# A change to a kernel

A Trainium2 kernel in raw Bass. Each change is traced through the code before it is run; then its result is given, and at the end why.

## The inputs

From the reference program:

~~~python
D_MODEL = 1024
BATCH = 1
SEQ = 1024
DEPTH = 1
CHUNK = 64
HEAD_DIM = 64
ATT_HEADS = (D_MODEL // 2) // HEAD_DIM
ATT_KV_HEADS = ATT_HEADS // 4
ATT_GROUP = ATT_HEADS // ATT_KV_HEADS
WINDOW = 128
WINDOW_CHUNKS = WINDOW // CHUNK
RWKV_HEADS = (D_MODEL // 2) // HEAD_DIM
ATT_WIDTH = ATT_HEADS * HEAD_DIM
KV_WIDTH = ATT_KV_HEADS * HEAD_DIM
RWKV_WIDTH = RWKV_HEADS * HEAD_DIM
MIX_WIDTH = ATT_WIDTH + RWKV_WIDTH
DECAY_LORA = 64
AAA_LORA = 64
GATE_LORA = 128
ATT_PROJ = ATT_WIDTH + 2 * KV_WIDTH
RWKV_PROJ = 3 * RWKV_WIDTH + DECAY_LORA + AAA_LORA + GATE_LORA
IN_PROJ = ATT_PROJ + RWKV_PROJ
ATT_SPLITS = [ATT_WIDTH, ATT_WIDTH + KV_WIDTH]
RWKV_SPLITS = [RWKV_WIDTH, 2 * RWKV_WIDTH, 3 * RWKV_WIDTH,
               3 * RWKV_WIDTH + DECAY_LORA, 3 * RWKV_WIDTH + DECAY_LORA + AAA_LORA]
D_FF = 2816
CONV_WIDTH = 3
NORM_EPS = 1e-6
GN_EPS = HEAD_DIM * 1e-5
kernel_name = "hymba_swa_sink_rwkv7_convglu_sandwich"
_drawn_inputs = setup_inputs
def setup_inputs(seed: int = 0) -> dict:
    key = jax.random.key(seed)
    ks = jax.random.split(key, 24)
    L = DEPTH
    nrm = lambda k, shape, scale: jax.random.normal(k, shape, jnp.float32) * scale
    gain = lambda k, n: 1.0 + nrm(k, (L, n), 0.02)
    return {
        "x": nrm(ks[0], (BATCH, SEQ, D_MODEL), 1.0),
        "norm_mix_pre": gain(ks[1], D_MODEL),
        "w_in": nrm(ks[2], (L, D_MODEL, IN_PROJ), D_MODEL ** -0.5),
        "attn_sinks": nrm(ks[3], (L, ATT_HEADS), 0.5),
        "rwkv_mu": jax.random.uniform(ks[4], (L, RWKV_PROJ), jnp.float32, 0.0, 1.0),
        "rwkv_w0": jax.random.uniform(ks[5], (L, RWKV_WIDTH), jnp.float32, -5.0, 1.0),
        "rwkv_w_w2": nrm(ks[6], (L, DECAY_LORA, RWKV_WIDTH), DECAY_LORA ** -0.5),
        "rwkv_a0": nrm(ks[7], (L, RWKV_WIDTH), 0.1),
        "rwkv_w_a2": nrm(ks[8], (L, AAA_LORA, RWKV_WIDTH), AAA_LORA ** -0.5),
        "rwkv_w_g2": nrm(ks[9], (L, GATE_LORA, RWKV_WIDTH), GATE_LORA ** -0.5),
        "rwkv_k_k": 0.85 + nrm(ks[10], (L, RWKV_WIDTH), 0.05),
        "rwkv_k_a": 1.0 + nrm(ks[11], (L, RWKV_WIDTH), 0.05),
        "rwkv_r_k": nrm(ks[12], (L, RWKV_HEADS, HEAD_DIM), 0.1),
        "rwkv_ln_w": gain(ks[13], RWKV_WIDTH),
        "rwkv_ln_b": nrm(ks[14], (L, RWKV_WIDTH), 0.01),
        "w_out": nrm(ks[15], (L, MIX_WIDTH, D_MODEL), MIX_WIDTH ** -0.5),
        "norm_mix_post": gain(ks[16], D_MODEL),
        "norm_ffn_pre": gain(ks[17], D_MODEL),
        "ffn_w_up": nrm(ks[18], (L, D_MODEL, 2 * D_FF), D_MODEL ** -0.5),
        "ffn_conv_w": nrm(ks[19], (L, CONV_WIDTH, 2 * D_FF), CONV_WIDTH ** -0.5),
        "ffn_conv_b": nrm(ks[20], (L, 2 * D_FF), 0.01),
        "ffn_w_down": nrm(ks[21], (L, D_FF, D_MODEL), D_FF ** -0.5),
        "norm_ffn_post": gain(ks[22], D_MODEL),
    }
def setup_inputs(seed=0):
    import zlib
    import numpy as np
    out = dict(_drawn_inputs(seed))
    spreads = {}
    factors = {'attn_sinks': 3.284,
     'rwkv_ln_w': 3.805,
     'rwkv_ln_b': 7.996,
     'norm_mix_post': 3.477,
     'norm_ffn_pre': 3.439,
     'ffn_conv_b': 6.858,
     'norm_ffn_post': 4.904}
    for name, (base, spread) in spreads.items():
        noise = np.random.default_rng([zlib.crc32(name.encode()), seed]).standard_normal(out[name].shape)
        drawn = base * np.exp(spread * noise) if base else spread * noise
        out[name] = __import__('jax').numpy.asarray(drawn.astype(out[name].dtype))
    for name, factor in factors.items():
        out[name] = (out[name] * factor).astype(out[name].dtype)
    return out
~~~

## The kernel

This version passes the check below. Parts that the changes do not touch are left out, as marked.

~~~python
from contextlib import ExitStack
import numpy as np
import concourse.bass as bass
from concourse import mybir
P = 128
D, SEQ, HALF, FF = 1024, 1024, 512, 2816
HALVES, NT = SEQ // HALF, HALF // P
KT = D // P
CH, HD, HEADS, NP = 64, 64, 8, 4
PJ = FF // P
WIN = 3 * CH
LEVELS = (1, 2, 4, 8, 16, 32)
RAWS, SPLITS = 4, 2
DECAY = float(np.exp(-0.5))
EPS, GN_EPS = 1e-6, HD * 1e-5
# ... lines 16 to 22 left out
class Steps:
# ... lines 24 to 26 left out
    def after(self, name, it=0):
        return self.base + self.names.index(name) + 1 + it * len(self.names)
    def end(self):
        return self.base + len(self.names) * self.times
    def step(self, name):
        assert self.names[self.at % len(self.names)] == name, (self.names[self.at % len(self.names)], name)
        self.at += 1
        return 1
# ... lines 35 to 37 left out
    vec = ["ms", "rstd", "xs0"] + [n for i in range(NT) for n in ([f"xs{i + 1}"] if i < 3 else []) + [f"lo{i}_0", f"lo{i}_1"]]
# ... lines 39 to 41 left out
def loop_steps(more, gated):
    g0, g1, g2 = gate_steps(gated)
    lv = [[f"Y{v}_0", f"Y{v}_1"] for v in range(7)]
    tt = [[f"TT{v}_0", f"TT{v}_1"] for v in range(7)]
# ... lines 46 to 58 left out
    vec = (["RT", "wend", "G0", "G1", "Y1_0", "TT1_0", "Y1_1", "TT1_1", "sb0", "sb1", "MKA0", "mx0", "mx1"]
           + lv[2] + ["sb2"] + tt[2] + ["mx2", "sb3", "mx3", "m", "nm", "sd", "MKA1"] + g0
           + lv[3] + ["MRB0"] + tt[3] + g1 + lv[4] + ["MRB1"] + tt[4] + lv[5] + ["MRK0"] + tt[5] + g2 + ["MRK1", "den", "rden"]
           + lv[6] + tt[6] + (["Lp"] if more else []) + ["bon", "Ha", "PV"]
           + (["AN", "BT", "KT", "Vst"] if more else []) + ["Hb"])
    pool = ["RK", "tab", "Wa"] + (["glw", "glb", "gbv", "gg"] if gated else []) + ["BV", "Wb"] + (["KP", "BP"] if more else [])
    return pe, act, vec, pool
def plan(sems):
    npe, nact, nvec = norm_steps()
    units = [f"u{u}" for u in range(20)]
# ... lines 69 to 71 left out
    phases = {
        "norm": (npe, nact + first, nvec, [], 1),
        "rkv": (units[:4], both, shift, units[:4], 3),
        "lora": (units[:4], both, shift[:8] + [f"kr{p}" for p in range(NP)], units[:4], 1),
        "q": (units[:4] + ["ss", "vt"] + [f"{k}{p}" for p in range(NP) for k in "wa"] + [f"bc{p}" for p in range(NP)],
              ["s0", "e0", "th", "sg", "s1", "e1", "sq0", "sq1", "e2", "sq2", "sq3", "e3", "root"]
# ... lines 78 to 80 left out
              units[:4] + ["zp"], 1),
        "prep": ([], ["E", "Ei", "Ep", "qs", "kw"], ["Lp", "AN", "BT", "KT", "Vst", "scan1", "scan2", "scan3"],
                 ["KP", "BP"], 1),
        "mix_first": (*loop_steps(True, False), 1),
        "mix": (*loop_steps(True, True), NT - 2),
        "mix_end": (*loop_steps(False, True), 1),
        "gate": (["gp"] + [f"tr_{n}" for n in TURNS],
                 ["gb", "hi_a0", "gsq", "hi_a1"] + first + ["groot"] + [f"hi_{n}" for n in TURNS[2:]],
# ... lines 89 to 98 stand in the diff
               units[:4], PJ // 2),
        "down0": (units[:11], [f"s{u}" for u in range(11)] + ["f0", "f1"], ["f2", "f3"], units[:11], 1),
        "down1": (units[:11], [f"s{u}" for u in range(9)] + ["f0", "f1"], ["f2", "f3"], units[:11], 1),
        "last": ([], [f"sq{i}" for i in range(NT)] + ["root"],
                 ["ms", "rstd"] + [f"{k}{i}" for i in range(NT) for k in ("m", "y")], [], 1),
    }
    base = dict(pe=0, act=0, vec=4, pool=3)
    s11 = phases["down0"][1]
    early = {"norm": ([], [], [], [], 1),
             "down0": (units[:5] + [n for i in range(NT) for n in [f"tr{i}_0", f"tr{i}_1", f"u{5 + i}"]] + units[9:11],
                       s11[:3] + ["sq0", "sq1", s11[3], "sq2", "sq3", s11[4], "root"]
                       + [n for i in range(NT) for n in (s11[5 + i], f"hi{i}_0", f"hi{i}_1")] + s11[9:],
                       nvec + ["f2", "f3"], units[:11], 1),
             "down1": (units[:11], s11, ["f2", "f3"], units[:11], 1)}
    halves = []
    for hf in range(HALVES):
        half = {}
        for name, row in phases.items():
            if name == "norm" and hf:
# ... lines 118 to 127 left out
def build(nc, a, out):
    with ExitStack() as ctx:
# ... lines 130 to 140 left out
        bank = [ctx.enter_context(nc.psum_tensor(f"bank{b}", [P, 512], F32)) for b in range(8)]
# ... lines 142 to 153 left out
        gain = sb("gain", [P, D])
        small = sb("small", [P, 64])
# ... lines 156 to 162 left out
        xhi = sb("xhi", [P, KT, HALF], F32R)
        xlo = sb("xlo", [P, KT, HALF], F32R)
# ... lines 165 to 187 left out
        sq = [sb(f"sq{p}", [P, HALF]) for p in range(NP)]
# ... lines 189 to 213 left out
        hres = sb("hres", [P, NT, D])
        fo_at = cursor[0]
        cr = [[sb(f"cr{n}{m}", [P, 2 + HALF]) for m in range(2)] for n in range(2)]
        cc = [[sb(f"cc{n}{m}", [P, HALF]) for m in range(2)] for n in range(2)]
        gl = sb("gl", [P, HALF])
        endF = cursor[0]
# ... lines 220 to 225 stand in the diff
        sems = {e: sem(f"{e}_steps") for e in ("pe", "act", "vec", "pool")}
        const_in, mix_in = sem("const_in"), sem("mix_in")
        w_in_ = [sem(f"w_raw{n}") for n in range(RAWS)]
        x_in, gain_in, h_in, y_out = sem("x_in"), sem("gain_in"), sem("h_in"), sem("y_out")
        halves, order = plan(sems)
        pe_steps, act_steps, vec_steps, pool_steps = (sems[n] for n in ("pe", "act", "vec", "pool"))
        def after(hf, phase, eng, name, it=0):
            return halves[hf][phase][eng].after(name, it)
# ... lines 234 to 243 left out
        class Pass:
            def __init__(self, hf, ph, it=0):
                self.steps, self.it = halves[hf][ph]["vec"], it
                self.step = self.steps.step
            def after(self, name):
                return self.steps.after(name, self.it)
        def begin(e, hf, phase, me):
            steps = halves[hf][phase]
            if hf or phase != "norm":
                e.wait_ge(pe_steps, steps["pe"].base)
                e.wait_ge(act_steps, steps["act"].base)
            e.wait_ge(vec_steps, steps["vec"].base)
            e.wait_ge(pool_steps, steps["pool"].base)
# ... lines 257 to 266 left out
        for hf in range(HALVES):
# ... lines 268 to 271 left out
        def landed(hf, ph, u, it=0):
# ... lines 273 to 303 left out
        def split_lo(e, hf, ph, u, it):
            e.wait_ge(act_steps, hi_done(hf, ph, u, it))
            e.tensor_tensor(wlo[u % SPLITS][:], raw[u % RAWS][:], whi[u % SPLITS][:].bitcast(F32),
                            ALU.subtract).then_inc(pool_steps, halves[hf][ph]["pool"].step(f"u{u}"))
        block = ctx.enter_context(nc.Block())
        @block.sync
        def _(e):
            for dst, src in ((par, "par"), (cst, "cst")):
                e.dma_start(dst[:], a[src]).then_inc(const_in, 16)
            def load(hf, ph, u, it, src, dst=None):
                used = slot_before(hf, ph, u, it, RAWS)
                if used:
                    e.wait_ge(pool_steps, after(used[0], used[1], "pool", f"u{used[2]}", used[3]))
# ... lines 317 to 322 left out
            def x_tiles(hf):
                for i in range(NT):
                    e.dma_start(xr[:, i, :], xrow[:, hf * NT + i, :]).then_inc(x_in, 16)
                e.dma_start(gain[:], a["g_mix_pre"]).then_inc(gain_in, 16)
# ... lines 327 to 331 left out
            for hf in range(HALVES):
# ... lines 333 to 338 left out
                before = halves[hf - 1]["last"] if hf else halves[hf]["norm"]
                e.wait_ge(pe_steps, before["pe"].end())
                e.wait_ge(act_steps, before["act"].end())
                e.wait_ge(vec_steps, before["vec"].end())
# ... lines 343 to 349 left out
                e.wait_ge(act_steps, after(hf, "mix_end", "act", "Y"))
                e.wait_ge(vec_steps, after(hf, "mix_end", "vec", "Hb"))
                e.wait_ge(sems["pe"], halves[hf]["mix_end"]["pe"].end())
                e.dma_start(gain[:], a["g_mix_post"]).then_inc(gain_in, 16)
                for u in range(8):
                    if u == 6:
# ... lines 356 to 371 stand in the diff
                for n in range(2):
                    for u in range(11):
                        if u == 5 and n == 0 and hf + 1 < HALVES:
                            e.wait_ge(vec_steps, halves[hf]["up"]["vec"].end())
                            e.wait_ge(act_steps, halves[hf]["up"]["act"].end())
                            x_tiles(hf + 1)
                        if u == 5 and n == 1:
                            e.wait_ge(vec_steps, halves[hf]["down0"]["vec"].end())
                            e.dma_start(gain[:], a["g_ffn_post"]).then_inc(gain_in, 16)
                        load(hf, f"down{n}", u, 0, wd[:, 2 * u:2 * u + 2, 512 * n:512 * n + 512], r2[u % RAWS])
                if hf + 1 < HALVES:
                    first_units(hf + 1)
                    e.wait_ge(pe_steps, halves[hf]["down1"]["pe"].end())
                for i in range(NT):
                    e.wait_ge(vec_steps, after(hf, "last", "vec", f"y{i}"))
                    e.dma_start(yrow[:, hf * NT + i, :], hres[:, i, :]).then_inc(y_out, 16)
            e.wait_ge(y_out, 16 * NT * HALVES)
        @block.tensor
        def _(e):
# ... lines 391 to 395 left out
            def norm_tile(hf, ph, i, src):
                e.wait_ge(vec_steps, after(hf, ph, "vec", f"xs{i}"))
                for b in range(2):
                    if i >= 2:
                        e.wait_ge(vec_steps, after(hf, ph, "vec", f"lo{i - 2}_{b}"))
                    turn(hf, ph, f"tr{i}_{b}", bank[2 * (i % 2) + b], [src[:, i, P * k:P * k + P] for k in range(4 * b, 4 * b + 4)])
            def columns(hf, ph, u, it, dst):
                e.wait_ge(pool_steps, after(hf, ph, "pool", f"u{u}", it))
                hi = whi[u % SPLITS][:].rearrange("p (k n) -> p k n", k=KT)
                lo = wlo[u % SPLITS][:].rearrange("p (k n) -> p k n", k=KT)
# ... lines 406 to 410 left out
            def rows(hf, ph, u, it, lhs_hi, lhs_lo, k0, banks, first_k, last_k):
                e.wait_ge(pool_steps, after(hf, ph, "pool", f"u{u}", it))
                hi = whi[u % SPLITS][:].rearrange("p (k n) -> p k n", k=2)
                lo = wlo[u % SPLITS][:].rearrange("p (k n) -> p k n", k=2)
# ... lines 415 to 422 left out
            def lora_tiles(hf):
                ph = "q"
                st = halves[hf][ph]["pe"]
                e.wait_ge(act_steps, after(hf, ph, "act", "sq3"))
                for p in range(NP):
                    m = e.matmul(bank[6][0:8, :], ones8[:, p, :], sq[p][:], start=p == 0, stop=p == NP - 1)
                m.then_inc(pe_steps, st.step("ss"))
# ... lines 430 to 627 left out
            for hf in range(HALVES):
                if hf == 0:
                    begin(e, hf, "norm", "pe")
                    for i in range(NT):
                        norm_tile(hf, "norm", i, xr)
                    e.wait_ge(vec_steps, after(hf, "norm", "vec", "lo3_1"))
                else:
                    e.wait_ge(vec_steps, after(hf - 1, "down0", "vec", "lo3_1"))
# ... lines 636 to 648 left out
                begin(e, hf, "mix_first", "pe")
# ... lines 650 to 653 left out
                begin(e, hf, "gate", "pe")
                st = halves[hf]["gate"]["pe"]
                e.matmul(bank[7][:], sg[:, P * (NT - 1):P * NT], wg2[:], start=True, stop=True).then_inc(pe_steps, st.step("gp"))
                for n, name in enumerate(TURNS):
                    i = n % NT
                    if n >= NT:
                        e.wait_ge(vec_steps, after(hf, "gate", "vec", f"lo_a{i}"))
                    if name == "y3":
                        e.wait_ge(pool_steps, after(hf, "gate", "pool", "gg"))
                    turn(hf, "gate", f"tr_{name}", bank[i], [(rows_y if n >= NT else rows_a)[:, i, P * k:P * k + P] for k in range(4)])
                begin(e, hf, "out", "pe")
# ... lines 665 to 673 stand in the diff
                        e.wait_ge(act_steps, after(hf, "up", "act", f"e{'gv'[u % 2]}{u // 2}", g - 1))
                        columns(hf, "up", u, g, bank[u])
                e.wait_ge(vec_steps, after(hf, "up", "vec", "lo1", PJ // 2 - 2))
                for n in range(2):
                    if n:
                        e.wait_ge(act_steps, after(hf, "down0", "act", "f1"))
                        e.wait_ge(vec_steps, after(hf, "down0", "vec", "f3"))
                    for u in range(11):
                        if u == 10 and n == 0:
                            e.wait_ge(vec_steps, after(hf, "up", "vec", "lo1", PJ // 2 - 1))
                        if n == 0 and hf + 1 < HALVES and 5 <= u < 9:
                            norm_tile(hf, "down0", u - 5, xr)
                        rows(hf, f"down{n}", u, 0, ghi, glo, 2 * u, bank[4:8], 0, PJ - 1)
        @block.scalar
        def _(e):
            e.wait_ge(const_in, 32)
            def square(hf, ph, i, src, junk=jk):
                if i:
                    e.wait_ge(act_steps, after(hf, ph, "act", f"sq{i - 1}"))
                e.activation(junk[:], src[:, i, :], ACT.Square, accum_out=small[:, i:i + 1]).then_inc(act_steps, halves[hf][ph]["act"].step(f"sq{i}"))
            def root(hf, ph):
                e.wait_ge(vec_steps, after(hf, ph, "vec", "ms"))
                e.activation(small[:, 8:12], small[:, 4:8], ACT.Sqrt).then_inc(act_steps, halves[hf][ph]["act"].step("root"))
            def columns_hi(hf, ph, i):
                for b in range(2):
                    e.wait_ge(pe_steps, after(hf, ph, "pe", f"tr{i}_{b}"))
                    e.activation(xhi[:, 4 * b:4 * b + 4, P * i:P * i + P],
                                 bank[2 * (i % 2) + b][:].rearrange("p (k n) -> p k n", k=4), ACT.Copy).then_inc(act_steps, halves[hf][ph]["act"].step(f"hi{i}_{b}"))
            def ready(hf, ph, t):
# ... lines 703 to 706 left out
                if ph != "prep":
                    e.wait_ge(vec_steps, after(hf, ph, "vec", "wend", it))
                    e.wait_ge(pool_steps, tile_counts(hf, ph, t - 1)[1]("pool", "BP"))
# ... lines 710 to 715 left out
            def mix_tile(hf, ph, t):
# ... lines 717 to 732 left out
                def ex(h):
                    act(f"ex{h}", pr[:, h, CH:2 * P], scb[:, h, :], ACT.Exp, bias=den8[:, 1, h:h + 1],
                        accum_out=den8[:, 3, h:h + 1])
# ... lines 736 to 738 left out
                e.wait_ge(pool_steps, last("pool", "BV"))
# ... lines 740 to 780 left out
            for hf in range(HALVES):
# ... lines 782 to 821 left out
                def squares(p):
                    k_p = rkv[:, 1, :, P * p:P * p + P]
                    e.activation(sq[p][:].rearrange("p (t n) -> p t n", t=NT), k_p, ACT.Square,
                                 scale=par[:, KK_ + p:KK_ + p + 1]).then_inc(act_steps, st.step(f"sq{p}"))
# ... lines 826 to 838 left out
                e.wait_ge(pe_steps, after(hf, "q", "pe", "ss"))
                e.activation(rn[:, 0, :], bank[6][0:8, :], ACT.Sqrt).then_inc(act_steps, st.step("root"))
                for p in range(NP):
                    for nm, dst_, off, b in (("w", sig, W0, 4), ("a", av, A0, 5)):
                        e.wait_ge(pe_steps, after(hf, "q", "pe", f"{nm}{p}"))
                        e.activation(dst_[:, :, P * p:P * p + P],
                                     bank[b][:].rearrange("p (t n) -> p t n", t=NT), ACT.Sigmoid,
                                     bias=par[:, off + p:off + p + 1]).then_inc(act_steps, st.step(f"{nm}_{p}"))
# ... lines 847 to 855 left out
                begin(e, hf, "gate", "act")
                st = halves[hf]["gate"]["act"]
                def hi(name):
                    n = TURNS.index(name)
                    b, i = n // NT, n % NT
                    e.wait_ge(pe_steps, after(hf, "gate", "pe", f"tr_{name}"))
                    e.activation(xhi[:, 4 * b:4 * b + 4, P * i:P * i + P],
                                 bank[i][:].rearrange("p (k n) -> p k n", k=4), ACT.Copy).then_inc(act_steps, st.step(f"hi_{name}"))
                e.wait_ge(pe_steps, after(hf, "gate", "pe", "gp"))
                e.activation(gb[:], bank[7][:], ACT.Copy).then_inc(act_steps, st.step("gb"))
                hi("a0")
                e.wait_ge(vec_steps, after(hf, "gate", "vec", "gyc"))
                e.activation(gsq[:], gyn[:], ACT.Square).then_inc(act_steps, st.step("gsq"))
                hi("a1")
                for u in range(2):
                    split_hi(e, hf, "out", u, 0, st, f"s{u}")
                e.wait_ge(vec_steps, after(hf, "gate", "vec", "gvar"))
                e.activation(den8[:, 7, :], den8[:, 6, :], ACT.Sqrt).then_inc(act_steps, st.step("groot"))
                for name in TURNS[2:]:
# ... lines 875 to 880 stand in the diff
                        split_hi(e, hf, "up", u - 6, 0, st, f"s{u}")
# ... lines 882 to 897 stand in the diff
                    for u in range(4):
                        n, m, k = u // 2, u % 2, "gv"[u % 2]
                        if u < 2:
                            split_hi(e, hf, "up", u + 2, g, st, f"s{u}")
                        elif last:
                            split_hi(e, hf, "down0", u - 2, 0, st, f"s{u}")
                        else:
                            split_hi(e, hf, "up", u - 2, g + 1, st, f"s{u}")
                        e.wait_ge(pe_steps, after(hf, "up", "pe", f"u{u}", g))
                        e.wait_ge(vec_steps, after(hf, "up", "vec", f"k{k}{n}", g - 1))
                        e.activation(cr[n][m][:, 2:2 + HALF], bank[u][:], ACT.Copy).then_inc(act_steps, st.step(f"e{k}{n}"))
                        if m:
                            e.wait_ge(vec_steps, after(hf, "up", "vec", f"0g{n}", g))
                            e.wait_ge(vec_steps, after(hf, "up", "vec", f"m{1 - n}", g if n else g - 1))
# ... lines 912 to 915 left out
                for n in range(2):
                    ph = f"down{n}"
                    st = halves[hf][ph]["act"]
                    for u in range(11):
# ... lines 920 to 925 left out
                        if n == 0 and hf + 1 < HALVES:
                            if u in (2, 3):
                                e.wait_ge(x_in, 16 * NT * (hf + 2))
                                e.wait_ge(pe_steps, halves[hf]["up"]["pe"].end())
                                square(hf, ph, 2 * u - 4, xr)
                                square(hf, ph, 2 * u - 3, xr)
                            elif u == NT:
                                root(hf, ph)
                            elif 0 <= u - NT - 1 < NT:
                                columns_hi(hf, ph, u - NT - 1)
# ... lines 936 to 938 left out
                begin(e, hf, "last", "act")
                for i in range(NT):
                    square(hf, "last", i, fo, fj)
                root(hf, "last")
        @block.vector
        def _(e):
            for n, cell in enumerate((shcar[:], cvcar[:], vA[:, 0, :], H[0][:])):
                e.memset(cell, 0.0).then_inc(sems["vec"], 1)
            e.wait_ge(const_in, 32)
            def rstd(v, hf, ph):
                e.wait_ge(act_steps, after(hf, ph, "act", "sq3"))
                e.tensor_scalar(small[:, 4:8], small[:, 0:4], 1.0 / D, EPS, ALU.mult, ALU.add).then_inc(vec_steps, v.step("ms"))
# ... lines 951 to 956 stand in the diff
                def scaled(i):
                    e.scalar_tensor_tensor(dst[:, i, :], src[:, i, :], small[:, 12 + i:13 + i], gain[:], ALU.mult, ALU.mult).then_inc(vec_steps, v.step(f"xs{i}"))
                scaled(0)
# ... lines 960 to 969 stand in the diff
                e.wait_ge(act_steps, copied)
                e.wait_ge(vec_steps, v.after(f"b{n}"))
                e.tensor_tensor(shd[:], s[:, 0:HALF], s[:, 1:1 + HALF], ALU.subtract).then_inc(vec_steps, v.step(f"d{n}"))
                e.wait_ge(vec_steps, v.after(f"d{n}"))
                x, y = shd[:], s[:, 1:1 + HALF]
                if four:
                    x, y = (z.rearrange("p (t n) -> p t n", t=NT) for z in (x, y))
                e.scalar_tensor_tensor(dst, x, mu, y, ALU.mult, ALU.add).then_inc(vec_steps, v.step(f"s{n}"))
                e.tensor_copy(car, s[:, HALF:HALF + 1]).then_inc(vec_steps, v.step(f"c{n}"))
            def ready(hf, ph, t, part=2):
                v = Pass(hf, ph, tile_pass(ph, t - 1))
                def tile(x):
                    return x[:, bass.ds(t, 1), :].rearrange("p a d -> p (a d)")
                if part != 1:
                    e.tensor_tensor(Lp[:], tile(L), tile(sig), ALU.subtract).then_inc(vec_steps, v.step("Lp"))
                if part != 0:
                    e.wait_ge(act_steps, after(hf, ph, "act", "Ep", v.it))
                    e.scalar_tensor_tensor(AN[:], tile(kk), -1.0, Ep[:], ALU.mult, ALU.mult).then_inc(vec_steps, v.step("AN"))
                    e.tensor_tensor(BT[:], tile(av), Ei[:], ALU.mult).then_inc(vec_steps, v.step("BT"))
                    e.tensor_tensor(KTl[:], tile(rkv[:, 1]), Ei[:], ALU.mult).then_inc(vec_steps, v.step("KT"))
                    e.tensor_copy(Vst[:], tile(rkv[:, 2])).then_inc(vec_steps, v.step("Vst"))
            def centre(v, t):
                rows = rows_y[:, bass.ds(t, 1), :].rearrange("p a (h n) -> p (a h) n", h=HEADS)
                e.tensor_reduce(den8[:, 8, :], rows, AX, ALU.add).then_inc(vec_steps, v.step("gsum"))
                e.wait_ge(vec_steps, v.after("gsum"))
                e.tensor_scalar(den8[:, 8, :], den8[:, 8, :], 1.0 / HD, None, ALU.mult).then_inc(vec_steps, v.step("gmean"))
                e.wait_ge(vec_steps, v.after("gmean"))
                e.tensor_tensor(gyn[:].rearrange("p (h n) -> p h n", h=HEADS), rows,
                                den8[:, 8, :].unsqueeze(2).to_broadcast([P, HEADS, HD]), ALU.subtract).then_inc(vec_steps, v.step("gyc"))
            def variance(v, squared):
                e.wait_ge(act_steps, squared)
                e.tensor_reduce(den8[:, 6, :], gsq[:].rearrange("p (h n) -> p h n", h=HEADS), AX, ALU.add).then_inc(vec_steps, v.step("gssq"))
                e.wait_ge(vec_steps, v.after("gssq"))
                e.tensor_scalar(den8[:, 6, :], den8[:, 6, :], 1.0 / HD, GN_EPS, ALU.mult, ALU.add).then_inc(vec_steps, v.step("gvar"))
            def scale(v, root):
                e.wait_ge(act_steps, root)
                e.reciprocal(den8[:, 8, :], den8[:, 7, :]).then_inc(vec_steps, v.step("grstd"))
                e.wait_ge(vec_steps, v.after("grstd"))
                g8 = gyn[:].rearrange("p (h n) -> p h n", h=HEADS)
                e.tensor_tensor(g8, g8, den8[:, 8, :].unsqueeze(2).to_broadcast([P, HEADS, HD]), ALU.mult).then_inc(vec_steps, v.step("gyn"))
            def mix_tile(hf, ph, t):
# ... lines 1011 to 1018 left out
                def masked(name, dst, odd, b, mask, src=None):
                    e.wait_ge(pe_steps, done("pe", name))
                    e.tensor_tensor(dst[:, odd], four(b[:]), over(mask), ALU.mult).then_inc(vec_steps, v.step(name))
                def scores(j):
                    h2 = slice(4 * (j % 2) + 2 * (j // 2), 4 * (j % 2) + 2 * (j // 2) + 2)
                    e.wait_ge(pe_steps, done("pe", f"sc{j}"))
                    e.tensor_tensor(scb[:, h2, :], bank[6 + j % 2][:, 0:2 * WIN].rearrange("p (a n) -> p a n", a=2), table[:, h2, :], ALU.add).then_inc(vec_steps, v.step(f"sb{j}"))
                def highest(j):
                    h2 = slice(4 * (j % 2) + 2 * (j // 2), 4 * (j % 2) + 2 * (j // 2) + 2)
                    e.wait_ge(vec_steps, v.after(f"sb{j}"))
                    e.tensor_reduce(den8[:, 0, h2], scb[:, h2, :], AX, ALU.max).then_inc(vec_steps, v.step(f"mx{j}"))
# ... lines 1030 to 1032 left out
                def TT(lv):
                    for odd in range(2):
                        e.wait_ge(pe_steps, done("pe", f"TT{lv}_{odd}"))
                        e.tensor_tensor(Tt[:, odd], four(bank[4 + odd][:]), Tt[:, odd], ALU.add).then_inc(vec_steps, v.step(f"TT{lv}_{odd}"))
                e.wait_ge(pe_steps, last("pe", "YU"))
                e.tensor_tensor(RT[:], tile(rkv[:, 0]), E[:], ALU.mult).then_inc(vec_steps, v.step("RT"))
                e.wait_ge(pool_steps, last("pool", "Wb"))
# ... lines 1040 to 1042 left out
                e.wait_ge(pool_steps, last("pool", "BV"))
                for odd in range(2):
                    masked(f"Y1_{odd}", Yb, odd, bank[4 + odd], level[0])
                    e.wait_ge(vec_steps, v.after(f"Y1_{odd}"))
                    e.tensor_tensor(Tt[:, odd], Yb[:, odd], over(ident), ALU.add).then_inc(vec_steps, v.step(f"TT1_{odd}"))
# ... lines 1048 to 1092 left out
                for c in range(2):
# ... lines 1094 to 1097 left out
                    e.tensor_tensor(H[1 - c][:], HW[:], b[:, 0:NP * HD].rearrange("p (a n) -> p a n", a=NP), ALU.add).then_inc(vec_steps, v.step("H" + nm))
                    if c == 0:
                        e.wait_ge(pe_steps, done("pe", "PV"))
                        e.wait_ge(vec_steps, v.after("rden"))
                        e.tensor_tensor(rows_a[:, bass.ds(t, 1), :].rearrange("p a (h n) -> p (a h) n", h=HEADS), bank[6][:].rearrange("p (h n) -> p h n", h=HEADS),
                                        den8[:, 0, :].unsqueeze(2).to_broadcast([P, HEADS, CH]), ALU.mult).then_inc(vec_steps, v.step("PV"))
                    if c == 0 and ph != "mix_end":
                        e.wait_ge(pool_steps, last("pool", "BP"))
                        ready(hf, ph, t + 1, 1)
            for hf in range(HALVES):
# ... lines 1108 to 1124 left out
                for p in range(NP):
                    e.tensor_scalar(kk[:, :, P * p:P * p + P], rkv[:, 1, :, P * p:P * p + P], par[:, KK_ + p:KK_ + p + 1], None, ALU.mult).then_inc(vec_steps, v.step(f"kr{p}"))
                v = Pass(hf, "q")
                e.wait_ge(act_steps, after(hf, "q", "act", "root"))
                e.tensor_scalar(rn[:, 1, :], rn[:, 0, :], 1e-12, None, ALU.max).then_inc(vec_steps, v.step("nmax"))
                e.wait_ge(vec_steps, v.after("nmax"))
                e.reciprocal(rn[:, 2, :], rn[:, 1, :]).then_inc(vec_steps, v.step("rn"))
                for p in range(NP):
# ... lines 1133 to 1138 left out
                    e.tensor_scalar(tmp, av[part], 1.0, par[:, KA + p:KA + p + 1], ALU.subtract, ALU.mult).then_inc(vec_steps, v.step(f"t{p}"))
                    e.wait_ge(vec_steps, v.after(f"t{p}"))
                    e.scalar_tensor_tensor(k_p, tmp, 1.0, k_p, ALU.add, ALU.mult).then_inc(vec_steps, v.step(f"k{p}"))
                def scan(v, t):
                    e.tensor_tensor_scan(L[:, t, :], chunks[:], sig[:, t, :], 0.0, ALU.mult, ALU.add).then_inc(vec_steps, v.step(f"scan{t}"))
                e.wait_ge(act_steps, after(hf, "q", "act", "w_3"))
                scan(v, 0)
                for p in range(NP):
                    part = (slice(None), slice(None), slice(P * p, P * p + P))
                    e.wait_ge(pe_steps, after(hf, "q", "pe", f"bc{p}"))
                    e.tensor_tensor(kk[part], kk[part], bank[p][:].rearrange("p (t n) -> p t n", t=NT), ALU.mult).then_inc(vec_steps, v.step(f"kn{p}"))
                    e.wait_ge(vec_steps, v.after(f"kn{p}"))
                    e.tensor_tensor(av[part], av[part], kk[part], ALU.mult).then_inc(vec_steps, v.step(f"b{p}"))
                begin(e, hf, "prep", "vec")
                ready(hf, "prep", 0)
                for t in range(1, NT):
                    scan(Pass(hf, "prep"), t)
                begin(e, hf, "mix_first", "vec")
# ... lines 1157 to 1160 left out
                begin(e, hf, "gate", "vec")
                v = Pass(hf, "gate")
                def lo(name):
                    n = TURNS.index(name)
                    b, i = n // NT, n % NT
                    e.wait_ge(act_steps, after(hf, "gate", "act", f"hi_{name}"))
                    cols = (slice(None), slice(4 * b, 4 * b + 4), slice(P * i, P * i + P))
                    e.tensor_tensor(xlo[cols], bank[i][:].rearrange("p (k n) -> p k n", k=4), xhi[cols].bitcast(F32), ALU.subtract).then_inc(vec_steps, v.step(f"lo_{name}"))
                centre(v, NT - 1)
                lo("a0")
                variance(v, after(hf, "gate", "act", "gsq"))
                lo("a1")
                scale(v, after(hf, "gate", "act", "groot"))
# ... lines 1174 to 1196 stand in the diff
                    for n in range(2):
                        def col(first, m):
                            return par[:, bass.ds(g * 2 + (first + PJ * m + n), 1)]
                        gv = list(enumerate("gv"))
                        for m, k in gv:
                            e.tensor_copy(cr[n][m][:, 0:2], cvcar[:, bass.ds(g * 2 + (PJ * m + n), 1), :].rearrange("p a n -> p (a n)")).then_inc(vec_steps, v.step(f"i{k}{n}"))
                        for m, k in gv:
                            e.wait_ge(act_steps, after(hf, "up", "act", f"e{k}{n}", g))
                            e.tensor_scalar(cc[n][m][:], cr[n][m][:, 2:2 + HALF], col(CW + 4 * PJ, m), col(CB, m), ALU.mult, ALU.add).then_inc(vec_steps, v.step(f"c{k}{n}"))
                            for tap in (1, 0):
                                e.wait_ge(vec_steps, v.after(f"{'c' if tap else '1'}{k}{n}"))
                                e.scalar_tensor_tensor(cc[n][m][:], cr[n][m][:, tap:tap + HALF], col(CW + 2 * PJ * tap, m), cc[n][m][:], ALU.mult, ALU.add).then_inc(vec_steps, v.step(f"{tap}{k}{n}"))
                            e.tensor_copy(cvcar[:, bass.ds(g * 2 + (PJ * m + n), 1), :].rearrange("p a n -> p (a n)"), cr[n][m][:, HALF:HALF + 2]).then_inc(vec_steps, v.step(f"k{k}{n}"))
                        e.wait_ge(act_steps, after(hf, "up", "act", f"ge{n}", g))
                        e.wait_ge(vec_steps, v.after(f"0v{n}"))
                        e.tensor_tensor(cc[n][0][:], gl[:], cc[n][1][:], ALU.mult).then_inc(vec_steps, v.step(f"m{n}"))
                        e.wait_ge(vec_steps, v.after(f"m{n}"))
                        part = ghi[:, bass.ds(g * 2 + n, 1), :].rearrange("p a d -> p (a d)")
                        e.tensor_copy(part, cc[n][0][:]).then_inc(vec_steps, v.step(f"hi{n}"))
                        e.wait_ge(vec_steps, v.after(f"hi{n}"))
                        e.tensor_tensor(glo[:, bass.ds(g * 2 + n, 1), :].rearrange("p a d -> p (a d)"), cc[n][0][:], part.bitcast(F32), ALU.subtract).then_inc(vec_steps, v.step(f"lo{n}"))
                for n in range(2):
# ... lines 1219 to 1232 stand in the diff
                    e.tensor_tensor(hres[:, i, :], hres[:, i, :], fo[:, i, :], ALU.add).then_inc(vec_steps, v.step(f"y{i}"))
        @block.gpsimd
        def _(e):
            for cell in (kT[:, 0:P], HW[:], rn[:, 0, :]):
                e.memset(cell, 0.0).then_inc(sems["pool"], 1)
            e.wait_ge(const_in, 32)
            def tt(hf, ph, name, dst, x, y, op):
                e.tensor_tensor(dst, x, y, op).then_inc(pool_steps, halves[hf][ph]["pool"].step(name))
            def ready(hf, ph, t):
# ... lines 1242 to 1245 left out
                tt(hf, ph, "KP", c8(KP), c8(KTl), wc, ALU.mult)
                tt(hf, ph, "BP", c8(BP), c8(BT), wc, ALU.mult)
            def gate(hf, ph, t, scaled, gated):
# ... lines 1249 to 1253 left out
                e.wait_ge(pool_steps, steps.after("glw", it))
                tt(hf, ph, "glb", gyn[:], gyn[:], lnb[:], ALU.add)
                e.wait_ge(pool_steps, steps.after("glb", it))
                tt(hf, ph, "gbv", gyn[:], gyn[:], row(bv), ALU.add)
                e.wait_ge(pool_steps, steps.after("gbv", it))
                e.wait_ge(act_steps, gated)
                tt(hf, ph, "gg", row(rows_y), gyn[:], gb[:], ALU.mult)
            def mix_tile(hf, ph, t):
# ... lines 1262 to 1268 left out
                e.tensor_copy(table[:, :, 0:CH], edge[:]).then_inc(pool_steps, halves[hf][ph]["pool"].step("tab"))
# ... lines 1270 to 1283 left out
            for hf in range(HALVES):
# ... lines 1285 to 1289 left out
                for ph in ("lora", "q"):
                    for u in range(4):
                        split_lo(e, hf, ph, u, 0)
# ... lines 1293 to 1295 left out
                e.memset(pr[:, :, 0:CH], 0.0).then_inc(pool_steps, st.step("zp"))
                begin(e, hf, "prep", "pool")
                ready(hf, "prep", 0)
                begin(e, hf, "mix_first", "pool")
                e.wait_ge(mix_in, 128 * (hf + 1))
                mix_tile(hf, "mix_first", 0)
                with e.Fori(1, NT - 1) as t:
                    mix_tile(hf, "mix", t)
                mix_tile(hf, "mix_end", NT - 1)
                begin(e, hf, "gate", "pool")
                st = halves[hf]["gate"]["pool"]
                e.tensor_copy(kT[:, 0:P], kT[:, HALF:HALF + P]).then_inc(pool_steps, st.step("kT"))
                e.tensor_copy(vA[:, 0, :], vA[:, NT, :]).then_inc(pool_steps, st.step("vA"))
# ... lines 1309 to 1315 stand in the diff
                        split_lo(e, hf, "up", u, g)
                for n in range(2):
                    for u in range(11):
                        split_lo(e, hf, f"down{n}", u, 0)
def constants():
    f = np.float32
    i = np.arange(P)
# ... lines 1323 to 1384 left out
~~~

## The check

Each version is built for the chip and then run in the instruction-level simulator with its race detector on. The run must end, and the outputs must be finite and agree with the reference within bounds. A version can fail by a data race, a semaphore race, a deadlock, NaN or inf, wrong values, a read of memory that it has not written, or a refusal by the build. The simulator fills memory that was never written with NaN and refuses most reads of bytes that still belong to an earlier tile.

## Change 1, to the kernel above

~~~diff
--- before.py
+++ after.py
@@ -89,10 +89,14 @@
                  gate_steps(True)[0] + ["lo_a0"] + gate_steps(True)[1] + ["lo_a1"] + gate_steps(True)[2]
                  + [f"lo_{n}" for n in TURNS[2:]],
                  ["kT", "vA", "glw", "glb", "gbv", "gg"], 1),
-        "out": (units[:8], [f"s{u}" for u in range(8)], [], units[:8], 1),
-        "post": ([], [f"{k}{i}" for i in range(NT) for k in ("sqa", "sqb", "root")],
-                 [f"{k}{i}" for i in range(NT) for k in ("ss", "ms", "rstd", "ma", "mb", "h")], [], 1),
-        "fnorm": (npe, nact, nvec, [], 1),
+        "out": (units[:8], [f"s{u}" for u in range(5)] + [f"qa{i}" for i in range(NT)] + ["s5", "s6", "s7"],
+                [], units[:8], 1),
+        "post": (npe, [f"qb{i}" for i in range(NT)] + ["proot", "sq0", "root0", "sq1", "root1", "hi0_0", "hi0_1",
+                       "sq2", "root2", "sq3", "root3"] + [f"hi{i}_{b}" for i in range(1, NT) for b in range(2)],
+                 ["ss", "pms", "prstd", "ma0", "mb0", "h0", "ma1", "mb1", "ma2", "mb2", "h2", "ms0", "rstd0", "xs0",
+                  "ma3", "mb3", "h3", "ms1", "rstd1", "xs1", "lo0_0", "lo0_1", "ms2", "rstd2", "xs2", "lo1_0", "lo1_1",
+                  "ms3", "rstd3", "xs3", "lo2_0", "lo2_1", "lo3_0", "lo3_1"],
+                 ["h1"], 1),
         "up": (units[:4], ["s0", "eg0", "s1", "ev0", "ge0", "s2", "eg1", "s3", "ev1", "ge1"],
                [f"{k}{n}" for n in range(2) for k in
                 ("ig", "iv", "cg", "1g", "0g", "kg", "cv", "1v", "0v", "kv", "m", "hi", "lo")],
@@ -220,6 +224,8 @@
         xt_at = free
         xn = nc.alloc_sbuf_tensor_at("s_xn", [P, NT, D], F32, offset=xt_at)
         jk = nc.alloc_sbuf_tensor_at("s_jk", [P, D], F32, offset=xhi_at + KT * HALF * 4)
+        gain2 = nc.alloc_sbuf_tensor_at("s_gain2", [P, D], F32, offset=xt_at + 4096 * NT)
+        pj = nc.alloc_sbuf_tensor_at("s_pj", [P, D], F32, offset=fo_at)
         fj = nc.alloc_sbuf_tensor_at("s_fj", [P, D], F32, offset=xt_at)
         xr, fo = (nc.alloc_sbuf_tensor_at(f"s_{n}", [P, NT, D], F32, offset=fo_at) for n in ("xr", "fo"))
         assert max(endB, endD, endF, cursor[0]) <= nc.sbuf_usable_end
@@ -356,16 +362,16 @@
                         e.wait_ge(pe_steps, halves[hf]["gate"]["pe"].end())
                         e.wait_ge(act_steps, halves[hf]["gate"]["act"].end())
                         e.wait_ge(vec_steps, halves[hf]["gate"]["vec"].end())
+                        e.wait_ge(pool_steps, halves[hf]["gate"]["pool"].end())
                         for i in range(NT):
                             e.dma_start(hres[:, i, :], xrow[:, hf * NT + i, :]).then_inc(h_in, 16)
+                        e.dma_start(gain2[:], a["g_ffn_pre"]).then_inc(h_in, 16)
                     n, k = u // 4, 2 * (u % 4)
                     c = slice(512 * n, 512 * n + 512)
                     load(hf, "out", u, 0, wo.rearrange("(k p) n -> p k n", p=P)[:, k:k + 2, c], r2[u % RAWS])
                 for u in range(4):
                     c = (u % 2) * FF + P * (u // 2)
                     load(hf, "up", u, 0, wu[:, :, c:c + P], r3[u])
-                e.wait_ge(vec_steps, halves[hf]["post"]["vec"].end())
-                e.dma_start(gain[:], a["g_ffn_pre"]).then_inc(gain_in, 16)
                 with e.Fori(1, PJ // 2) as g:
                     for u in range(4):
                         load(hf, "up", u, g, wu[:, :, bass.ds(g * 256 + ((u % 2) * FF + P * (u // 2)), P)], r3[u])
@@ -665,9 +671,8 @@
                 for u in range(8):
                     n = u // 4
                     rows(hf, "out", u, 0, xhi, xlo, 2 * (u % 4), bank[4 * n:4 * n + 4], 0, KT - 1)
-                begin(e, hf, "fnorm", "pe")
                 for i in range(NT):
-                    norm_tile(hf, "fnorm", i, xn)
+                    norm_tile(hf, "post", i, xn)
                 begin(e, hf, "up", "pe")
                 with e.Fori(0, PJ // 2) as g:
                     for u in range(4):
@@ -875,6 +880,12 @@
                     hi(name)
                 st = halves[hf]["out"]["act"]
                 for u in range(8):
+                    if u == 5:
+                        e.wait_ge(pe_steps, after(hf, "out", "pe", "u3"))
+                        for i in range(NT):
+                            if i:
+                                e.wait_ge(act_steps, after(hf, "out", "act", f"qa{i - 1}"))
+                            e.activation(pj[:, 0:512], bank[i][:], ACT.Square, accum_out=small[:, 16 + i:17 + i]).then_inc(act_steps, st.step(f"qa{i}"))
                     if u < 6:
                         split_hi(e, hf, "out", u + 2, 0, st, f"s{u}")
                     else:
@@ -882,16 +893,24 @@
                 begin(e, hf, "post", "act")
                 st = halves[hf]["post"]["act"]
                 for i in range(NT):
-                    e.activation(jk[:, 0:512], bank[i][:], ACT.Square, accum_out=small[:, 16:17]).then_inc(act_steps, st.step(f"sqa{i}"))
-                    e.activation(jk[:, 512:1024], bank[4 + i][:], ACT.Square, accum_out=small[:, 17:18]).then_inc(act_steps, st.step(f"sqb{i}"))
+                    if i:
+                        e.wait_ge(act_steps, after(hf, "post", "act", f"qb{i - 1}"))
+                    e.activation(pj[:, 0:512], bank[4 + i][:], ACT.Square, accum_out=small[:, 20 + i:21 + i]).then_inc(act_steps, st.step(f"qb{i}"))
+                e.wait_ge(vec_steps, after(hf, "post", "vec", "pms"))
+                e.activation(small[:, 28:32], small[:, 24:28], ACT.Sqrt).then_inc(act_steps, st.step("proot"))
+                for i in range(NT):
+                    if i == 1:
+                        e.wait_ge(pool_steps, after(hf, "post", "pool", "h1"))
+                    else:
+                        e.wait_ge(vec_steps, after(hf, "post", "vec", f"h{i}"))
+                    e.wait_ge(act_steps, after(hf, "post", "act", f"sq{i - 1}" if i else "qb3"))
+                    e.activation(pj[:], hres[:, i, :], ACT.Square, accum_out=small[:, i:i + 1]).then_inc(act_steps, st.step(f"sq{i}"))
                     e.wait_ge(vec_steps, after(hf, "post", "vec", f"ms{i}"))
-                    e.activation(small[:, 20:21], small[:, 19:20], ACT.Sqrt).then_inc(act_steps, st.step(f"root{i}"))
-                begin(e, hf, "fnorm", "act")
-                for i in range(NT):
-                    square(hf, "fnorm", i, hres)
-                root(hf, "fnorm")
-                for i in range(NT):
-                    columns_hi(hf, "fnorm", i)
+                    e.activation(small[:, 8 + i:9 + i], small[:, 4 + i:5 + i], ACT.Sqrt).then_inc(act_steps, st.step(f"root{i}"))
+                    if i == 1:
+                        columns_hi(hf, "post", 0)
+                for i in range(1, NT):
+                    columns_hi(hf, "post", i)
                 begin(e, hf, "up", "act")
                 st = halves[hf]["up"]["act"]
                 def hidden(g, last):
@@ -951,6 +970,11 @@
                 e.wait_ge(act_steps, after(hf, ph, "act", "root"))
                 e.reciprocal(small[:, 12:16], small[:, 8:12]).then_inc(vec_steps, v.step("rstd"))
                 e.wait_ge(vec_steps, v.after("rstd"))
+            def columns_lo(v, hf, ph, i):
+                for b in range(2):
+                    e.wait_ge(act_steps, after(hf, ph, "act", f"hi{i}_{b}"))
+                    cols = (slice(None), slice(4 * b, 4 * b + 4), slice(P * i, P * i + P))
+                    e.tensor_tensor(xlo[cols], bank[2 * (i % 2) + b][:].rearrange("p (k n) -> p k n", k=4), xhi[cols].bitcast(F32), ALU.subtract).then_inc(vec_steps, v.step(f"lo{i}_{b}"))
             def norm(v, hf, ph, src, dst, gains):
                 rstd(v, hf, ph)
                 e.wait_ge(gain_in, 16 * gains)
@@ -960,10 +984,7 @@
                 for i in range(NT):
                     if i + 1 < NT:
                         scaled(i + 1)
-                    for b in range(2):
-                        e.wait_ge(act_steps, after(hf, ph, "act", f"hi{i}_{b}"))
-                        cols = (slice(None), slice(4 * b, 4 * b + 4), slice(P * i, P * i + P))
-                        e.tensor_tensor(xlo[cols], bank[2 * (i % 2) + b][:].rearrange("p (k n) -> p k n", k=4), xhi[cols].bitcast(F32), ALU.subtract).then_inc(vec_steps, v.step(f"lo{i}_{b}"))
+                    columns_lo(v, hf, ph, i)
             def shift_tile(v, n, copied, mu, car, dst, four=True):
                 s = shr[n % 2]
                 e.tensor_copy(s[:, 0:1], car).then_inc(vec_steps, v.step(f"b{n}"))
@@ -1174,23 +1195,44 @@
                 for name in TURNS[2:]:
                     lo(name)
                 begin(e, hf, "post", "vec")
-                e.wait_ge(gain_in, 16 * (4 * hf + 2))
-                e.wait_ge(h_in, 16 * NT * (hf + 1))
                 v = Pass(hf, "post")
-                for i in range(NT):
-                    e.wait_ge(act_steps, after(hf, "post", "act", f"sqb{i}"))
-                    e.tensor_tensor(small[:, 18:19], small[:, 16:17], small[:, 17:18], ALU.add).then_inc(vec_steps, v.step(f"ss{i}"))
-                    e.wait_ge(vec_steps, v.after(f"ss{i}"))
-                    e.tensor_scalar(small[:, 19:20], small[:, 18:19], 1.0 / D, EPS, ALU.mult, ALU.add).then_inc(vec_steps, v.step(f"ms{i}"))
-                    e.wait_ge(act_steps, after(hf, "post", "act", f"root{i}"))
-                    e.reciprocal(small[:, 21:22], small[:, 20:21]).then_inc(vec_steps, v.step(f"rstd{i}"))
-                    e.wait_ge(vec_steps, v.after(f"rstd{i}"))
-                    e.scalar_tensor_tensor(xn[:, i, 0:512], bank[i][:], small[:, 21:22], gain[:, 0:512], ALU.mult, ALU.mult).then_inc(vec_steps, v.step(f"ma{i}"))
-                    e.scalar_tensor_tensor(xn[:, i, 512:1024], bank[4 + i][:], small[:, 21:22], gain[:, 512:1024], ALU.mult, ALU.mult).then_inc(vec_steps, v.step(f"mb{i}"))
+                e.wait_ge(act_steps, after(hf, "post", "act", "qb3"))
+                e.tensor_tensor(small[:, 24:28], small[:, 16:20], small[:, 20:24], ALU.add).then_inc(vec_steps, v.step("ss"))
+                e.wait_ge(vec_steps, v.after("ss"))
+                e.tensor_scalar(small[:, 24:28], small[:, 24:28], 1.0 / D, EPS, ALU.mult, ALU.add).then_inc(vec_steps, v.step("pms"))
+                e.wait_ge(act_steps, after(hf, "post", "act", "proot"))
+                e.reciprocal(small[:, 40:44], small[:, 28:32]).then_inc(vec_steps, v.step("prstd"))
+                e.wait_ge(vec_steps, v.after("prstd"))
+                e.wait_ge(gain_in, 16 * (3 * hf + 2))
+                e.wait_ge(h_in, 16 * (NT + 1) * (hf + 1))
+                def mixture(i):
+                    e.scalar_tensor_tensor(xn[:, i, 0:512], bank[i][:], small[:, 40 + i:41 + i], gain[:, 0:512], ALU.mult, ALU.mult).then_inc(vec_steps, v.step(f"ma{i}"))
+                    e.scalar_tensor_tensor(xn[:, i, 512:1024], bank[4 + i][:], small[:, 40 + i:41 + i], gain[:, 512:1024], ALU.mult, ALU.mult).then_inc(vec_steps, v.step(f"mb{i}"))
+                def residual(i):
                     e.wait_ge(vec_steps, v.after(f"mb{i}"))
                     e.tensor_tensor(hres[:, i, :], hres[:, i, :], xn[:, i, :], ALU.add).then_inc(vec_steps, v.step(f"h{i}"))
-                begin(e, hf, "fnorm", "vec")
-                norm(Pass(hf, "fnorm"), hf, "fnorm", hres, xn, 4 * hf + 3)
+                def normalised(i):
+                    e.wait_ge(act_steps, after(hf, "post", "act", f"sq{i}"))
+                    e.tensor_scalar(small[:, 4 + i:5 + i], small[:, i:i + 1], 1.0 / D, EPS, ALU.mult, ALU.add).then_inc(vec_steps, v.step(f"ms{i}"))
+                    e.wait_ge(act_steps, after(hf, "post", "act", f"root{i}"))
+                    e.reciprocal(small[:, 12 + i:13 + i], small[:, 8 + i:9 + i]).then_inc(vec_steps, v.step(f"rstd{i}"))
+                    e.wait_ge(vec_steps, v.after(f"rstd{i}"))
+                    e.scalar_tensor_tensor(xn[:, i, :], hres[:, i, :], small[:, 12 + i:13 + i], gain2[:], ALU.mult, ALU.mult).then_inc(vec_steps, v.step(f"xs{i}"))
+                mixture(0)
+                residual(0)
+                mixture(1)
+                mixture(2)
+                residual(2)
+                normalised(0)
+                mixture(3)
+                residual(3)
+                normalised(1)
+                columns_lo(v, hf, "post", 0)
+                normalised(2)
+                columns_lo(v, hf, "post", 1)
+                normalised(3)
+                columns_lo(v, hf, "post", 2)
+                columns_lo(v, hf, "post", 3)
                 begin(e, hf, "up", "vec")
                 with e.Fori(0, PJ // 2) as g:
                     v = Pass(hf, "up", g)
@@ -1219,14 +1261,14 @@
                     ph = f"down{n}"
                     v = Pass(hf, ph)
                     if n == 0 and hf + 1 < HALVES:
-                        norm(v, hf, ph, xr, xr, 4)
+                        norm(v, hf, ph, xr, xr, 3)
                     e.wait_ge(pe_steps, after(hf, ph, "pe", "u10"))
                     for i in (2, 3):
                         e.tensor_copy(fo[:, i, 512 * n:512 * n + 512], bank[4 + i][:]).then_inc(vec_steps, v.step(f"f{i}"))
                 begin(e, hf, "last", "vec")
                 v = Pass(hf, "last")
                 rstd(v, hf, "last")
-                e.wait_ge(gain_in, 16 * (5 + 3 * hf))
+                e.wait_ge(gain_in, 16 * (4 + 2 * hf))
                 for i in range(NT):
                     e.scalar_tensor_tensor(fo[:, i, :], fo[:, i, :], small[:, 12 + i:13 + i], gain[:], ALU.mult, ALU.mult).then_inc(vec_steps, v.step(f"m{i}"))
                     e.wait_ge(vec_steps, v.after(f"m{i}"))
@@ -1309,7 +1351,11 @@
                 gate(hf, "gate", NT - 1, after(hf, "gate", "vec", "gyn"), after(hf, "gate", "act", "gb"))
                 for u in range(8):
                     split_lo(e, hf, "out", u, 0)
-                for u in range(4):
+                for u in range(2):
+                    split_lo(e, hf, "up", u, 0)
+                e.wait_ge(vec_steps, after(hf, "post", "vec", "mb1"))
+                tt(hf, "post", "h1", hres[:, 1, :], hres[:, 1, :], xn[:, 1, :], ALU.add)
+                for u in range(2, 4):
                     split_lo(e, hf, "up", u, 0)
                 with e.Fori(1, PJ // 2) as g:
                     for u in range(4):
~~~

### Trace

1. Hunks in order.
- Plan: "out" act gains `qa0..3` between `s4` and `s5`. "post" now holds `npe`, a new act list, a new vec list and pool `["h1"]`. "fnorm" goes.
- Buffers: `gain2` is 4096 bytes at `xt_at + 4096 * NT`, just behind `xn`; `pj` is at `fo_at`.
- Sync: a wait on the end of gate's pool steps, a fifth `h_in` DMA for `gain2`, and the `g_ffn_pre` load into `gain` removed with its wait.
- PE: `norm_tile(hf, "post", i, xn)` without a `begin`, banks 0 to 3.
- Act: `qa` in out; `qb`, `proot`, `sq`/`root` per tile and `columns_hi` in post.
- Vector: `columns_lo` factored out; post rewritten; gain counts 3*hf+2, 3 and 4+2*hf.
- Pool: up u0 and u1, then `h1`, then up u2 and u3.

2. Gain counts. Loads are now: mix_pre 1, mix_post 2, mix_pre for half 1 at 3, ffn_post 4, mix_post 5, ffn_post 6. The waits ask 2 and 5 in post, 3 in down0, 4 and 6 in last. These agree. `h_in` gets five increments of 16 per half, and `16 * (NT + 1) * (hf + 1)` gives 80 and 160. These agree too. The removed wait on post's vec end guarded only the removed `gain` load; the next `gain` load, in `x_tiles(1)`, waits for the end of up's vec steps.

3. Does `qa` read a finished bank? It waits for pe "u3" of out. Units 0 to 3 accumulate in `bank[0:4]` with k0 = 0, 2, 4, 6, so u3 closes the group, and the PSUM page states that matmuls complete in program order. PE is then on banks 4 to 7, so no bank is shared. Code order is s0..s4, qa0..qa3, s5..s7, as planned. Unit 7's split (s5) now stands behind `qa`, which needs only pe u3; that unit was split at s1 in gate. No cycle.

4. Is `pj` free at `qa`? It overlays the start of `cr`, `xr` and `fo`. PE's out units follow `begin(e, hf, "out", "pe")`, which waits for all gate steps, so `qa` comes after gate. `cr` is next written after `begin(e, hf, "up", ...)`, past all of post's act steps. The accumulators use `small` columns 16..19 and 20..23, sums 24..27, roots 28..31, reciprocals 40..43, and the per-tile norm uses 0..15; they are disjoint. `gain2` depends on the layout behind `free`, which is left out; the DMA does wait for all four engines' gate ends.

5. Post's banks. Tile 0's transposes write banks 0 and 1 after `xs0`; `ma0` and `ma1`, which read those, precede it on Vector's chain. Tile 1 writes banks 2 and 3 after `xs1`, issued after `ma3`; `h3` waits for `mb3`, and `ms1` follows. Semaphore `xs1` counts all earlier Vector steps. Tile 2 waits for `lo0_b`, tile 3 for `lo1_b`. The bank traffic is ordered.

6. Orders of the vec and act lists. Vector code: ss, pms, prstd, ma0, mb0, h0, ma1, mb1, ma2, mb2, h2, ms0, rstd0, xs0, ma3, mb3, h3, ms1, rstd1, xs1, lo0_0, lo0_1, and so on. It matches. Act: qb0..3, proot, sq0, root0, sq1, root1, hi0_0, hi0_1, sq2, root2, sq3, root3, then hi1 to hi3. It matches. `sq1` waits for `h1`, which waits for `mb1`, which precedes `ms0`; nothing turns back.

7. Pool's order. Does the counter agree with the plan? `after` returns `self.base + self.names.index(name) + 1 + ...`, an absolute value of the one `pool_steps` semaphore, and `begin` compares it with `base` values. In the phase dictionary "post" with `["h1"]` stands between "out" and "up". Let B be pool's count at the end of out. Then `h1` is B+1, up begins from base B+1, and up's u0, u1, u2 at g=0 are B+2, B+3, B+4. The accumulation of bases sits in lines left out, but the diff does not touch them, and one base per phase and engine cannot put `h1` inside up's first trip.

The Pool code issues, after out u7 (value B): `split_lo` up u0, `split_lo` up u1, then `wait_ge(... "mb1")` and `h1`, then u2 and u3. Real values are u0 → B+1, u1 → B+2, h1 → B+3, u2 → B+4. The `step` assertion looks only at the names inside one Steps object, so neither list objects.

8. Who waits for those values? Act, before sq1: `e.wait_ge(pool_steps, after(hf, "post", "pool", "h1"))` asks B+1. That is met by up u0's split, which needs only act's out s6 and the raw data, not `h1`. So `e.activation(pj[:], hres[:, i, :], ACT.Square, ...)` with i=1 reads `hres[:, 1, :]` with no order against Pool's `h1`, which writes these bytes in place.

Could another path order it? Act has passed root0, hence ms0, hence mb1 on Vector; that is the event that lets `h1` start, not its end. Between mb1 and sq1 stand ma2, mb2, h2, ms0 and root0, which is time but no wait on `h1`. No later pool value is awaited before sq1. Nothing closes this.

9. The same gap reaches Vector: `normalised(1)` waits for sq1, root1 and its own rstd1 only, then reads `hres[:, 1, :]` and writes `xn[:, 1, :]`, which `h1` reads. That is a second unordered pair.

10. Among the remaining pool waits, PE's up u0 asks B+2, really u1's completion, which is later and safe; u1 asks B+3, really `h1`, safe; from u2 on the values agree. Sync's reuse of raw slots for g=1 is late in the same way. No deadlock follows, since `h1` depends on mb1 alone and u1's split on act s7. All increments come from Pool in one order, so the wait is merely met too early, not by competing sources.

11. Weighing. All else traced is ordered, apart from the layout behind `free`, which cannot be seen. The pool count disagrees with the issue order in each half, and leaves Act's read of residual tile 1 unordered with Pool's write on every schedule. The race detector should report it, even if timing would let the sum land first. Stale values would come only behind that. The forecast is a data race on `hres[:, 1, :]`.

Verdict before the run: it fails with a data race (chance of passing: 6 in 100).

### Result

The version failed with a data race.

~~~text
RaceCondition: Single-core race (core 0)
READ(s_hres_136) without proper synchronization with prior op WRITE(s_hres_136) which is Pool instruction #86, but this READ is only synchronized with Pool instructions through #84.
Prior Instruction I-10402 :  PL TensorTensor wait:S[vec_steps]>=368 out=[dt.float32@s_hres_136_set+1024:[[4096, 128], [1, 1024]]] in=[dt.float32@s_hres_136_set+1024:[[4096, 128], [1, 1024]], dt.float32@s_xn_146_set+1024:[[4096, 128], [1, 1024]]] op=AluOpType.add  update:S[pool_steps]++1
Current Instruction I-6794 : ACT Activation wait:S[act_steps]>=272 out=[dt.float32@s_pj_149_set:[[1024, 128], [1, 1024]], dt.float32@s_small_59_set+1:[[64, 128], [1, 1]]] in=[dt.float32@s_hres_136_set+1024:[[4096, 128], [1, 1024]], 0, 1, 0] func=ActivationFunctionType.Square  update:S[act_steps]++1
~~~

## Trying a fix

Steps 7 and 8 found it: Pool #86 is `h1`, and Act's read is covered only through #84, up u0. Pool must issue `h1` first. Beside it, `root3` awaits `ms3`, behind `lo1_0`, which awaits `hi1_0` behind `root3`: a deadlock, cured by `hi1` after `root2`.

~~~diff
--- before.py
+++ after.py
@@ -93,5 +93,5 @@
                 [], units[:8], 1),
         "post": (npe, [f"qb{i}" for i in range(NT)] + ["proot", "sq0", "root0", "sq1", "root1", "hi0_0", "hi0_1",
-                       "sq2", "root2", "sq3", "root3"] + [f"hi{i}_{b}" for i in range(1, NT) for b in range(2)],
+                       "sq2", "root2", "hi1_0", "hi1_1", "sq3", "root3"] + [f"hi{i}_{b}" for i in range(2, NT) for b in range(2)],
                  ["ss", "pms", "prstd", "ma0", "mb0", "h0", "ma1", "mb1", "ma2", "mb2", "h2", "ms0", "rstd0", "xs0",
                   "ma3", "mb3", "h3", "ms1", "rstd1", "xs1", "lo0_0", "lo0_1", "ms2", "rstd2", "xs2", "lo1_0", "lo1_1",
@@ -908,7 +908,7 @@
                     e.wait_ge(vec_steps, after(hf, "post", "vec", f"ms{i}"))
                     e.activation(small[:, 8 + i:9 + i], small[:, 4 + i:5 + i], ACT.Sqrt).then_inc(act_steps, st.step(f"root{i}"))
-                    if i == 1:
-                        columns_hi(hf, "post", 0)
-                for i in range(1, NT):
+                    if i in (1, 2):
+                        columns_hi(hf, "post", i - 1)
+                for i in range(2, NT):
                     columns_hi(hf, "post", i)
                 begin(e, hf, "up", "act")
@@ -1352,9 +1352,7 @@
                 for u in range(8):
                     split_lo(e, hf, "out", u, 0)
-                for u in range(2):
-                    split_lo(e, hf, "up", u, 0)
                 e.wait_ge(vec_steps, after(hf, "post", "vec", "mb1"))
                 tt(hf, "post", "h1", hres[:, 1, :], hres[:, 1, :], xn[:, 1, :], ALU.add)
-                for u in range(2, 4):
+                for u in range(4):
                     split_lo(e, hf, "up", u, 0)
                 with e.Fori(1, PJ // 2) as g:
~~~

With `h1` directly after out u7, its real count equals the planned one, and `sq1` and `normalised(1)` follow the sum. `mb1` needs no later Pool step, so the move adds no cycle. `hi1` needs only tile 1's transposes, which follow `xs1`; `lo1`, `sq3`, `ms3` and `root3` can then proceed. The plan matches the new order. The placement of `gain2` behind `free` and left-out slot waits remain the likely risks. Chance of passing: 86 in 100.

The patched version passed the check.

The run confirms an end without race, deadlock or wrong values in the simulator; the patched version was not run on a chip. The patch cures both faults, though no run tested the `hi1` move alone. It gives up splitting up u0 and u1 ahead of `h1`. "Pool must issue `h1` first" is too strong: the real count is B+3, so having Act wait for `after(hf, "up", "pool", "u1")` would order `sq1` too.

## Why change 1 failed

The Trainium skill's big-picture page gives the race's rule: engines run in parallel and synchronise only through semaphores, so a wait for a count orders a step only where that count cannot be reached before the step's own increment. Before the change Vector added every residual into `hres` itself, and `begin` stood before "fnorm".

The second fault's rule is that each engine issues its steps in order, so cross-engine waits and both issue orders together may form no cycle. Act issued `hi1_0` after `root3`, Vector issued `ms3` after `lo1_1`, and each side would have waited for the other. Earlier, "fnorm" took one root for all tiles before any columns were copied.

A chip runs the same early wait and could square the tile before the residual is added. Chip timing is not run.

The trace in hindsight. The forecast was right, and for the real cause. Step 7 decided it: planned B+1 against real B+3.

Step 3 has one false remark: u3, the unit that `qa` waits for, "was split at s1 in gate". Gate's s0 and s1 split out units 0 and 1; unit 3 is split by out's own s1, through `split_hi(e, hf, "out", u + 2, 0, st, f"s{u}")`. That step still precedes `qa0`, so no cycle follows.

Step 6's "nothing turns back" is false, and with it step 11's "All else traced is ordered". Step 6 compared each engine's list with its own code, but not the two lists with each other, and so missed the deadlock at `root3` and `lo1_0`. The run did not reach it, because the race was reported first. Step 10's "No deadlock follows" holds for Pool's waits alone.

Step 7 inferred the base accumulation from left-out lines, and the message confirms it. Step 4 left `gain2`'s place open; the patched version keeps it and passes, so it is harmless in the simulator. Step 9's second pair, Vector against `h1`, was not reported; the patched version orders it through `sq1`.

To carry over. When work from two phases is interleaved on an engine whose steps count on one semaphore with absolute values, compare the real issue order with the phase order in the plan, because a name check inside each phase cannot see a swap between phases. Then follow the waits across engines as well, since lists that each match their own code can still form a cycle together.
